# A change to a kernel

A Trainium2 kernel in Tile. Each change is traced through the code before it is run; then its result is given, and at the end why.

## The inputs

From the reference program:

~~~python
D_MODEL = 1024
BATCH = 1
SEQ = 512
DEPTH = 1
D_CONV = D_MODEL // 2
CONV_WIDTH = 31
GROUP_DIM = 64
N_HEADS = 8
N_KV_HEADS = 2
HEAD_DIM = 64
D_ATTN = N_HEADS * HEAD_DIM
D_KV = N_KV_HEADS * HEAD_DIM
WINDOW = 128
BLOCK = 128
D_IN = 2 * D_CONV + D_ATTN + 2 * D_KV
N_GROUPS = 4
EXPERTS_PER_GROUP = 8
N_EXPERTS = N_GROUPS * EXPERTS_PER_GROUP
TOP_K = 2
D_EXPERT = D_MODEL // 4
ALPHA = (2.0 * DEPTH) ** 0.25
BETA = (8.0 * DEPTH) ** -0.25
EPS = 1e-5
NEG_INF = -1e30
kernel_name = "hymba_conformer_swa_sink_hmoe_deepnorm_adaln"
_drawn_inputs = setup_inputs
def setup_inputs(seed: int = 0) -> dict:
    key = jax.random.key(seed)
    ks = jax.random.split(key, 32)
    L, D = DEPTH, D_MODEL
    nrm = lambda k, shp, s: jax.random.normal(k, shp, jnp.float32) * s
    col_scale = jnp.concatenate([
        jnp.full((2 * D_CONV,), BETA), jnp.ones((D_ATTN + D_KV,)), jnp.full((D_KV,), BETA)])
    return {
        "x": nrm(ks[0], (BATCH, SEQ, D), 1.0),
        "c": nrm(ks[1], (BATCH, D), 1.0),
        "w_ada": nrm(ks[2], (L, D, 6 * D), 0.5 * D ** -0.5),
        "b_ada": nrm(ks[3], (L, 6 * D), 0.02),
        "w_in": nrm(ks[4], (L, D, D_IN), D ** -0.5) * col_scale,
        "b_in": nrm(ks[5], (L, D_IN), 0.02),
        "conv_w": nrm(ks[6], (L, CONV_WIDTH, D_CONV), CONV_WIDTH ** -0.5),
        "conv_b": nrm(ks[7], (L, D_CONV), 0.02),
        "conv_ln_g": 1.0 + nrm(ks[8], (L, D_CONV), 0.02),
        "conv_ln_b": nrm(ks[9], (L, D_CONV), 0.02),
        "conv_out_g": 1.0 + nrm(ks[10], (L, D_CONV), 0.02),
        "sinks": nrm(ks[11], (L, N_HEADS), 0.5),
        "attn_out_g": 1.0 + nrm(ks[12], (L, D_ATTN), 0.02),
        "w_out": nrm(ks[13], (L, D_CONV + D_ATTN, D), (D_CONV + D_ATTN) ** -0.5 * BETA),
        "b_out": nrm(ks[14], (L, D), 0.02),
        "ln1_g": 1.0 + nrm(ks[15], (L, D), 0.02),
        "ln1_b": nrm(ks[16], (L, D), 0.02),
        "w_router_group": nrm(ks[17], (L, D, N_GROUPS), D ** -0.5),
        "b_router_group": nrm(ks[18], (L, N_GROUPS), 0.01),
        "w_router_expert": nrm(ks[19], (L, D, N_EXPERTS), D ** -0.5),
        "b_router_expert": nrm(ks[20], (L, N_EXPERTS), 0.01),
        "w_gate": nrm(ks[21], (L, N_EXPERTS, D, D_EXPERT), D ** -0.5 * BETA),
        "w_up": nrm(ks[22], (L, N_EXPERTS, D, D_EXPERT), D ** -0.5 * BETA),
        "w_down": nrm(ks[23], (L, N_EXPERTS, D_EXPERT, D), D_EXPERT ** -0.5 * BETA),
        "ln2_g": 1.0 + nrm(ks[24], (L, D), 0.02),
        "ln2_b": nrm(ks[25], (L, D), 0.02),
    }
def setup_inputs(seed=0):
    import zlib
    import numpy as np
    out = dict(_drawn_inputs(seed))
    spreads = {}
    factors = {'b_ada': 4.806,
     'b_in': 5.545,
     'conv_b': 7.882,
     'conv_ln_g': 8.0,
     'conv_ln_b': 8.0,
     'conv_out_g': 8.0,
     'sinks': 8.0,
     'attn_out_g': 8.0,
     'b_out': 8.0,
     'ln1_g': 2.848,
     'ln1_b': 2.85,
     'w_router_group': 4.556,
     'b_router_group': 8.0,
     'w_router_expert': 4.519,
     'b_router_expert': 8.0,
     'w_gate': 4.15,
     'w_up': 3.991,
     'w_down': 4.012,
     'ln2_g': 2.859,
     'ln2_b': 2.806}
    for name, (base, spread) in spreads.items():
        noise = np.random.default_rng([zlib.crc32(name.encode()), seed]).standard_normal(out[name].shape)
        drawn = base * np.exp(spread * noise) if base else spread * noise
        out[name] = __import__('jax').numpy.asarray(drawn.astype(out[name].dtype))
    for name, factor in factors.items():
        out[name] = (out[name] * factor).astype(out[name].dtype)
    return out
~~~

## The kernel

This version passes the check below. Parts that the changes do not touch are left out, as marked.

~~~python
from contextlib import ExitStack
import concourse.bass as bass
import concourse.tile as tile
from concourse import mybir
from concourse.masks import make_identity
from concourse._compat import with_exitstack
F32 = mybir.dt.float32
F32R = mybir.dt.float32r
BF = mybir.dt.bfloat16
I32 = mybir.dt.int32
U32 = mybir.dt.uint32
AF = mybir.ActivationFunctionType
# ... lines 13 to 15 left out
P = 128
SEQ = 512
D = 1024
NB = 4
KD = 8
NE = 32
FE = 256
DC = 512
TAPS = 31
ALPHA = 2.0 ** 0.25
# ... lines 26 to 29 left out
def hymba_block(ctx, tc, x, c, w_ada, b_ada, w_in, b_in, conv_w, conv_b, conv_ln_g, conv_ln_b,
# ... lines 31 to 37 left out
    def pool(name, bufs=1, **kw):
        return ctx.enter_context(tc.tile_pool(name=name, bufs=bufs, **kw))
    cst = pool("cst")
# ... lines 41 to 49 left out
    pc1 = p1.enter_context(tc.tile_pool(name="cst1", bufs=1, side="right"))
# ... lines 51 to 56 left out
    def pstp(name):
        return ps.tile([P, 512], F32, tag="tp", name=name, bufs=2)
    def w4(name, dt=F32):
        return pr.tile([P, D], dt, tag="w4", name=name, bufs=4)
# ... lines 61 to 64 left out
    V, S, T, G = nc.vector, nc.scalar, nc.tensor, nc.gpsimd
    class Ring:
# ... lines 67 to 77 left out
        def done(self, n=1):
            self.end += n
            self.pump()
# ... lines 81 to 85 left out
    xacc = cst.tile([P, NB, D], F32, name="xacc")
# ... lines 87 to 91 left out
    rows = {}
# ... lines 93 to 101 left out
        rows[key] = r
# ... lines 103 to 112 left out
        rows[key] = r
# ... lines 114 to 123 left out
    brb = pc1.tile([P, 40], F32, name="brb")
# ... lines 125 to 127 left out
    wr = pc1.tile([P, KD, 40], F32, name="wr")
# ... lines 129 to 131 left out
    l1g = cst.tile([P, KD], F32, name="l1g")
    later_load(l1g, ln1_g[0].rearrange("(p k) -> p k", k=KD))
    l1b = cst.tile([P, KD], F32, name="l1b")
# ... lines 135 to 171 left out
    ident = cst.tile([P, P], F32, name="ident")
# ... lines 173 to 181 left out
    on512 = pc1.tile([P, P], F32, name="on512")
# ... lines 183 to 185 left out
    triu = cst.tile([P, P], BF, name="triu")
    G.affine_select(out=triu, in_=onesb, pattern=[[1, P]], compare_op=ALU.is_gt, fill=0.0,
# ... lines 188 to 190 left out
    G.affine_select(out=maskf[:, 0:128], in_=maskf[:, 0:128], pattern=[[1, P]],
                    compare_op=ALU.is_gt, fill=BIGN, base=0, channel_multiplier=-1)
    G.affine_select(out=maskf[:, 128:256], in_=maskf[:, 128:256], pattern=[[-1, P]],
                    compare_op=ALU.is_ge, fill=BIGN, base=0, channel_multiplier=1)
    maskb = pc1.tile([P, 256], BF, name="maskb")
    G.tensor_copy(maskb, maskf)
    iota1 = cst.tile([P, 512], F32, name="iota1")
    G.iota(iota1, pattern=[[1, 512]], base=0, channel_multiplier=0, allow_small_or_imprecise_dtypes=True)
    iota0 = cst.tile([P, 32], F32, name="iota0")
    G.iota(iota0, pattern=[[1, 32]], base=0, channel_multiplier=0, allow_small_or_imprecise_dtypes=True)
    epst = cst.tile([P, 1], F32, name="epst")
    V.memset(epst, EPS)
    mhalf = cst.tile([P, 1], F32, name="mhalf")
    V.memset(mhalf, -0.5)
    s4 = cst.tile([P, NB, 2, 4], F32, name="s4")
    V.memset(s4, 1.0)
    for k in range(2):
        G.iota(s4[:, :, k, 0], pattern=[[P, NB]], base=1, channel_multiplier=1, allow_small_or_imprecise_dtypes=True)
    tp = pstp("tp_stc")
    T.transpose(tp[:, 0:24], stc, ident[0:24, 0:24])
# ... lines 211 to 213 left out
    S.activation(sil, colc[:, 0:KD], AF.Silu)
    crep = pc1.tile([P, KD, 32], F32, tag="crep", name="crep")
    V.tensor_copy(crep, sil[:, :, None].to_broadcast([P, KD, 32]))
    bsc1 = pc1.tile([P, KD], F32, name="bsc1")
    V.tensor_scalar(bsc1, colc[:, 16:24], 1.0, None, op0=ALU.add)
    col = pc1.tile([P, 64], F32, name="col")
    cw = pc1.tile([P, NB, 32], F32, name="cw")
# ... lines 221 to 223 left out
    def columns():
        tp = pstp("tp_stg")
        T.transpose(tp[:, 0:64], stg, ident[0:64, 0:64])
        V.tensor_copy(col, tp[:, 0:64])
        tp = pstp("tp_cw")
        for g in range(4):
            T.transpose(tp[:, g * 32:g * 32 + TAPS], cws[:, g * P:(g + 1) * P], ident[:TAPS, :TAPS])
        V.tensor_copy(cw[:, :, 0:TAPS], tp[:, :P].rearrange("p (g t) -> p g t", t=32)[:, :, 0:TAPS])
    xT = ph.tile([P, KD, SEQ], F32, tag="b16", name="xT", bufs=1)
    def x_t(k):
        tp = pstp("tp_x")
        for b in range(NB):
            T.transpose(tp[:, b * P:(b + 1) * P], xacc[:, b, k * P:(k + 1) * P], ident)
        (V.tensor_copy if k % 2 else S.copy)(xT[:, k, :], tp)
    def ada0(acc, a, i):
        t = ck["a0", a, i].rearrange("p (kk v n) -> p kk v n", kk=2, v=2)
# ... lines 240 to 244 left out
        RS.done()
    sh1 = pc1.tile([P, KD], F32, name="sh1")
    sc1 = pc1.tile([P, KD], F32, name="sc1")
    def finish0(acc, a):
        ms = k2("ms0")
        V.tensor_copy(ms, acc)
        pc = pstp("pc0")[:, 0:8]
# ... lines 252 to 254 left out
        ks = slice(4 * a, 4 * a + 4)
        V.tensor_add(sc1[:, ks], pv[:, 1, :], bsc1[:, ks])
        V.tensor_add(sh1[:, ks], pv[:, 0, :], colc[:, 8 + 4 * a:12 + 4 * a])
    hh = pi.tile([P, KD, SEQ], F32R, name="hh")
    hl = pi.tile([P, KD, SEQ], F32R, name="hl")
    def h_hi(k):
        S.activation(hh[:, k, :], xT[:, k, :], AF.Identity, bias=sh1[:, k:k + 1], scale=sc1[:, k:k + 1])
    def h_lo(k):
        V.tensor_scalar(xT[:, k, :], xT[:, k, :], sc1[:, k:k + 1], sh1[:, k:k + 1], op0=ALU.mult, op1=ALU.add)
# ... lines 264 to 267 left out
    vt = pm_.tile([P, NB, P], F32, name="vt")
# ... lines 269 to 275 left out
    def split(u, a):
# ... lines 277 to 280 left out
        for i, src in enumerate(srcs):
            cs = slice(i * w, (i + 1) * w)
            S.activation(hi[:, :, cs], src[:, 4 * a:4 * a + 4, :], AF.Copy)
            V.tensor_sub(lo[:, :, cs], src[:, 4 * a:4 * a + 4, :], hi[:, :, cs].bitcast(F32))
        return hi, lo
    def mm(acc, w, a):
        hi, lo = w
        for i, (l, r) in enumerate(((hi, hh), (lo, hh), (hi, hl))):
# ... lines 289 to 292 left out
    def conv_groups(gs):
        yps = {}
        def v(g, j):
            if j == 0:
                V.tensor_scalar(y[:, g, :], vp[:, g, 0:SEQ], cw[:, g, 0:1], C("cb", g), op0=ALU.mult, op1=ALU.add)
            else:
                V.scalar_tensor_tensor(y[:, g, :], vp[:, g, j:j + SEQ], cw[:, g, j:j + 1], y[:, g, :],
                                       op0=ALU.mult, op1=ALU.add)
        def p(g, j):
            if j == 1:
                yps[g] = pm_.tile([P, SEQ], F32, tag="yp", name="yp", bufs=2)
                S.activation(yps[g], vp[:, g, j:j + SEQ], AF.Copy, scale=cw[:, g, j:j + 1])
                return
            t = pm_.tile([P, SEQ], F32, tag="yt", name="yt", bufs=2)
            S.activation(t, vp[:, g, j:j + SEQ], AF.Copy, scale=cw[:, g, j:j + 1])
            G.tensor_tensor(yps[g], yps[g], t, op=ALU.add)
        def m(g):
            G.tensor_tensor(y[:, g, :], y[:, g, :], yps[g], op=ALU.add)
# ... lines 311 to 318 left out
    held = {}
    def post_ua(g, acc):
        held[g] = acc
    def post_ub(g, acc):
        sg = pm_.tile([P, 512], F32, tag="sg", name="sg", bufs=2)
        S.activation(sg, acc, AF.Sigmoid, bias=C("bu", 4 + g))
        V.scalar_tensor_tensor(vp[:, g, 30:], held[g], C("bu", g), sg, op0=ALU.add, op1=ALU.mult)
        if g % 2:
            conv_groups((g - 1, g))
        RW.done()
    def post_q(j, acc):
        S.activation(qT[:, j, :], acc, AF.Identity, bias=C("bq", j))
        if j == 3:
            RW.done(2)
    def post_k(acc):
        S.activation(kT, acc, AF.Identity, bias=C("bkv", 0))
    def post_v(acc):
        vT = pm_.tile([P, 512], F32, tag="sg", name="vT", bufs=2)
        S.activation(vT, acc, AF.Identity, bias=C("bkv", 1))
        tp = pstp("tp_v")
        for b in range(NB):
            T.transpose(tp[:, b * P:(b + 1) * P], vT[:, b * P:(b + 1) * P], ident)
        V.tensor_copy(vt.rearrange("p b c -> p (b c)"), tp)
        RW.done()
# ... lines 343 to 351 left out
    def later():
        for s in (1, 2):
            acc = psB(f"ada{s}")
            ms = bm[:, s - 1, :]
            for k in range(KD):
# ... lines 357 to 360 left out
                RS.done()
                yield
            V.tensor_add(ms, acc, ms)
            yield
            nc.sync.dma_start(modd[s - 1], ms[0:P:32, :])
            yield
    lat = later()
    def step(n):
        for _ in range(n):
            next(lat, None)
# ... lines 371 to 376 stand in the diff
    w, accs = {}, {}
    h_hi(0)
    h_hi(1)
    h_lo(0)
    w[0, 0] = split(0, 0)
    for k in (2, 3):
        h_hi(k)
# ... lines 384 to 408 left out
    for i, (u, a) in enumerate(half):
# ... lines 410 to 421 left out
    pr0 = rws.enter_context(tc.tile_pool(name="rows0", bufs=1, side="right", reuse_waits="tile"))
    row = {}
    att = ExitStack()
    pa_ = att.enter_context(tc.tile_pool(name="att", bufs=1, side="right", reuse_waits="tile"))
# ... lines 426 to 438 left out
    def exp_table():
        i = S.preload_act_table_set("natural_log_exp_and_others")
        tc.keep_in_program_order(i)
    def rstd(pm, nm, rt=None):
        if rt is None:
            rt = pa_.tile([P, 512], F32, tag="t2", name=nm, bufs=4)
        S.activation(rt, pm, AF.Ln, bias=epst)
        S.activation(rt, rt, AF.Exp, scale=-0.5)
# ... lines 447 to 450 left out
    def scores(b):
        k0 = 0 if b else 1
        keys = slice((b - 1 + k0) * P, (b + 1) * P)
        mb = maskb[:, None, k0 * P:].to_broadcast([P, 2, 256 - k0 * P])
# ... lines 455 to 466 left out
    def soft(b):
# ... lines 468 to 470 left out
        nm = pa_.tile([P, 8], F32, tag="nm", name="nm", bufs=2)
        es = pa_.tile([P, 8], F32, tag="es", name="es", bufs=2)
        rs = pa_.tile([P, 8], F32, tag="rs", name="rs", bufs=2)
        for h in range(2):
            hs = slice(4 * h, 4 * h + 4)
            for i in (2 * h, 2 * h + 1):
                V.tensor_reduce(nm[:, 2 * i:2 * i + 2], sp[i][:, :, k0 * P:], axis=AX.X, op=ALU.max)
            V.scalar_tensor_tensor(nm[:, hs], nm[:, hs], 0.125, sinkj[:, hs], op0=ALU.mult, op1=ALU.max)
            V.tensor_sub(es[:, hs], sinkj[:, hs], nm[:, hs])
            V.tensor_scalar(nm[:, hs], nm[:, hs], -1.0, None, op0=ALU.mult)
            for i in (2 * h, 2 * h + 1):
                for j in range(2):
                    q = 2 * i + j
                    S.activation(ex[:, i, j, k0 * P:], sp[i][:, j, k0 * P:], AF.Exp, bias=nm[:, q:q + 1],
                                 scale=0.125, accum_out=rs[:, q:q + 1])
            S.activation(es[:, hs], es[:, hs], AF.Exp)
        for h in range(2):
# ... lines 488 to 490 left out
            for i in (2 * h, 2 * h + 1):
                for j in range(2):
                    q = 2 * i + j
                    V.tensor_scalar(ex[:, i, j, k0 * P:], ex[:, i, j, k0 * P:], rs[:, q:q + 1], None, op0=ALU.mult)
        st_[b] = ex
    def values(b):
# ... lines 497 to 499 left out
        for kt in range(k0, 2):
            for s in range(2):
                tp = pstp("tp_p")
                for j in range(4):
                    T.transpose(tp[:, j * P:(j + 1) * P], ex[:, 2 * (j // 2) + s, j % 2, kt * P:(kt + 1) * P], ident)
                pT = pa_.tile([P, 512], F32, tag="pT", name="pT", bufs=4)
                (V.tensor_copy if s else S.copy)(pT, tp)
# ... lines 507 to 512 left out
        sq = pa_.tile([P, 512], F32, tag="t2", name="sqa", bufs=4) if b < NB - 1 else k2("sqa")
        S.activation(sq, po, AF.Square)
        st_[b] = po, sq
    def att_rms(b, rt=None):
        po, sq = st_[b]
        pm = pstp("pm")
        T.matmul(pm, bd, sq, start=True, stop=True)
        rt = rstd(pm, "rta", rt)
        for j in range(4):
            js = slice(j * P, (j + 1) * P)
            V.scalar_tensor_tensor(yA[:, j, b * P:(b + 1) * P], po[:, js], C("ag", j), rt[:, js],
                                   op0=ALU.mult, op1=ALU.mult)
    def conv_mean():
        pm = pstp("lnm")
        for g in range(4):
            T.matmul(pm, on512, y[:, g, :], start=g == 0, stop=g == 3)
        for g in range(4):
            V.tensor_sub(y[:, g, :], y[:, g, :], pm)
            S.activation(vp[:, g, 0:512], y[:, g, :], AF.Square)
    def conv_norm():
        pv = pstp("lnv")
        for g in range(4):
            T.matmul(pv, on512, vp[:, g, 0:512], start=g == 0, stop=g == 3)
# ... lines 536 to 538 left out
    def conv_silu():
        for g in range(4):
            tc.keep_in_program_order(S.activation(y[:, g, :], y[:, g, :], AF.Silu, bias=C("cbb", g), scale=C("cg", g)))
        exp_table()
        for g in range(4):
            S.activation(vp[:, g, 0:512], y[:, g, :], AF.Square)
    def conv_rms():
# ... lines 546 to 549 left out
        for g in range(4):
            rt = rstd(pms[g], "rtr")
            V.scalar_tensor_tensor(y[:, g, :], y[:, g, :], C("cog", g), rt, op0=ALU.mult, op1=ALU.mult)
# ... lines 553 to 582 left out
    values(3)
    att_rms(2)
    step(99)
    row["bo"] = pc1.tile([P, D], F32, tag="bm", name="rbo")
    nc.sync.dma_start(row["bo"], bcast(b_out[0], P))
    row["g1"] = pr0.tile([P, D], F32, tag="rw", name="rg1")
    nc.sync.dma_start(row["g1"], bcast(flat[0, 0:1024], P))
# ... lines 590 to 604 stand in the diff
    mid.close()
    att.close()
    ringB = pool("ringB", NRB, reuse_waits="tile")
    pr = rws.enter_context(tc.tile_pool(name="rows", bufs=1, side="right", reuse_waits="tile"))
    ctx.enter_context(tc.manual_schedule())
    seq = [ringW] * NRW + [ringS] * (NRS - 4) + [ringB] * NRB + [ringS] * 4
    NR = len(seq)
# ... lines 612 to 617 left out
    def load_gu(e, a):
        t = echunk(f"gu{e}_{a}").rearrange("p (m k f) -> p m k f", m=2, k=4)
        for m, w in enumerate((w_gate, w_up)):
# ... lines 621 to 625 left out
        W[e, 2] = t
    loads = []
    for q in range(8):
        for e in [8 * j + q for j in (range(4) if q else (3, 2, 1, 0))]:
            loads += [lambda e=e, a=a: load_gu(e, a) for a in range(2)] + [lambda e=e: load_dn(e)]
    def emit_loads(upto):
        while loads and nck[0] < upto:
# ... lines 633 to 663 stand in the diff
            sx[b, "st"] = small("st", 12)
            sx[b, "xh"] = pr.tile([P, D], F32, name=f"xh{b}")
        po = psA("po")
        for i, k in enumerate([4, 5, 6, 7, 0, 1, 2, 3]):
            if i in mids:
                mids[i]()
            T.matmul(po.rearrange("t (c k) -> t c k", k=4), y[:, k, b * P:(b + 1) * P], wo[k][:, :, 4 * hf:4 * hf + 4],
                     start=i == 0, stop=i == KD - 1)
        xv = sx[b, "xh"].rearrange("t (k p) -> t p k", p=P)[:, :, 4 * hf:4 * hf + 4]
        tv = xacc[:, b, :].rearrange("t (p k) -> t p k", k=KD)[:, :, 4 * hf:4 * hf + 4]
        V.tensor_tensor(xv, po.rearrange("t (c k) -> t c k", k=4), tv, op=ALU.add)
        V.bn_stats(sx[b, "st"][:, hf * 6:(hf + 1) * 6], sx[b, "xh"][:, hf * 512:(hf + 1) * 512])
    def moments(b):
        mv = small("mv", 2)
        V.bn_aggr(mv, sx[b, "st"])
        ve = small("ve", 1)
        V.tensor_scalar(ve, mv[:, 1:2], EPS, None, op0=ALU.add)
        rst = small(f"rst{b}", 1)
        G.tensor_tensor(rst, ve, mhalf, op=ALU.pow)
# ... lines 683 to 691 stand in the diff
        S.activation(xh, xh, AF.Identity, bias=sx[b, "n"][1], scale=sx[b, "n"][0])
        nc.sync.dma_start(xhd[b * P:(b + 1) * P, :], xh)
    def residual1(b):
        tv = xacc[:, b, :].rearrange("t (p k) -> t p k", k=KD)
        G.tensor_tensor(tv, sx[b, "xh"].rearrange("t (k p) -> t p k", p=P),
                        row["lg"].rearrange("t (p k) -> t p k", k=KD), op=ALU.mult)
    def transposed(b, hf):
        xh = sx[b, "xh"]
        if hf == 0:
            sx[b, "xhT"] = pr.tile([P, KD, P], F32, tag="xhT", name="xhT")
        tp = pstp("tp_h")
# ... lines 703 to 710 stand in the diff
        n = len(bs)
        b0 = bs[0]
        lg = small("lg", 40 * n).rearrange("p (b c) -> p b c", b=n)
        for i, b in enumerate(bs):
            V.scalar_tensor_tensor(lg[:, i, :], pls[:, b, :], sx[b, "n"][0], sx[b, "n"][2], op0=ALU.mult, op1=ALU.add)
        g8 = small("g8", 8 * n).rearrange("p (b c) -> p b c", b=n)
        gi = small("gi", 8 * n, U32).rearrange("p (b c) -> p b c", b=n)
        for i in range(n):
            V.max(out=g8[:, i, :], in_=lg[:, i, 0:8])
        for i in range(n):
            V.max_index(gi[:, i, :], g8[:, i, :], lg[:, i, 0:8])
        gf = small("gf", n)
        V.tensor_copy(gf, gi[:, :, 0])
        om = small("om", 4 * n).rearrange("p (b g) -> p b g", b=n)
        V.tensor_tensor(om, iota0[:, None, 0:4].to_broadcast([P, n, 4]), gf[:, :, None].to_broadcast([P, n, 4]),
                        op=ALU.not_equal)
        em = small("em", 32 * n).rearrange("p (b c) -> p b c", b=n)
        for i in range(n):
            V.scalar_tensor_tensor(em[:, i, :].rearrange("p (g e) -> p g e", g=4),
                                   om[:, i, :, None].to_broadcast([P, 4, 8]), BIGN,
                                   lg[:, i, 8:40].rearrange("p (g e) -> p g e", g=4), op0=ALU.mult, op1=ALU.add)
        e8 = small("e8", 8 * n).rearrange("p (b c) -> p b c", b=n)
        ei = small("ei", 8 * n, U32).rearrange("p (b c) -> p b c", b=n)
        for i in range(n):
            V.max(out=e8[:, i, :], in_=em[:, i, :])
        for i in range(n):
            V.max_index(ei[:, i, :], e8[:, i, :], em[:, i, :])
        ef = small("ef", 2 * n)
        V.tensor_copy(ef.rearrange("p (b k) -> p b k", b=n), ei[:, :, 0:2])
        E = Eall[:, 2 * b0:2 * (b0 + n), :]
        V.tensor_tensor(E, iota0[:, None, :].to_broadcast([P, 2 * n, 32]), ef[:, :, None].to_broadcast([P, 2 * n, 32]),
                        op=ALU.is_equal)
        Ev = E.rearrange("p (b k) e -> p b k e", k=2)
        V.tensor_add(Aall[:, b0:b0 + n, :], Ev[:, :, 0, :], Ev[:, :, 1, :])
# ... lines 745 to 752 stand in the diff
            for bb in range(b):
                T.matmul(prk[:, b, :], onesb, Aall[:, bb, :], start=False, stop=bb == b - 1, skip_group_check=True)
    def first_slots(bs):
        n = len(bs)
        b0 = bs[0]
        E = Eall[:, 2 * b0:2 * (b0 + n), :]
        Ev = E.rearrange("p (b k) e -> p b k e", k=2)
        rk = rkall[:, 2 * b0:2 * (b0 + n)]
        rt = k2("rt")[:, 0:64 * n].rearrange("p (b k e) -> p b k e", b=n, k=2)
        V.tensor_mul(rt, Ev, prk[:, b0:b0 + n, None, :].to_broadcast([P, n, 2, 32]))
        V.tensor_reduce(rk, rt.rearrange("p b k e -> p (b k) e"), axis=AX.X, op=ALU.add)
        R = R32[:, 2 * b0:2 * (b0 + n), :]
        V.tensor_tensor(R, iota0[:, None, :].to_broadcast([P, 2 * n, 32]), rk[:, :, None].to_broadcast([P, 2 * n, 32]),
                        op=ALU.is_equal)
        Lt = Ltok[:, 2 * b0:2 * (b0 + n), :]
        V.tensor_tensor(Lt, E, s4[:, b0:b0 + n, :, 0].rearrange("p b k -> p (b k)")[:, :, None]
                        .to_broadcast([P, 2 * n, 32]), op=ALU.mult)
    def slots0(bs):
        for b in bs:
            for k in range(2):
                c = 2 * b + k
                for j in range(4):
                    T.matmul(psl[j * 32:(j + 1) * 32, 0:8], R32[:, c, :], Ltok[:, c, 8 * j:8 * j + 8],
                             start=c == 0, stop=c == 7, tile_position=(0, j * 32), skip_group_check=True)
    def gates(bs):
        n = len(bs)
        b0 = bs[0]
        dd = rt_[b0]
        gs = small("gs", n)
        V.tensor_reduce(gs, dd[:, :, 0:4], axis=AX.X, op=ALU.add)
        es = small("es", n)
        V.tensor_reduce(es, dd[:, :, 4:6], axis=AX.X, op=ALU.add)
        V.tensor_mul(es, es, gs)
        V.reciprocal(es, es)
        w2 = small("w2", 2 * n).rearrange("p (b k) -> p b k", k=2)
        V.tensor_mul(w2, dd[:, :, 4:6], es[:, :, None].to_broadcast([P, n, 2]))
        V.tensor_copy(s4[:, b0:b0 + n, :, 1].bitcast(F32R), w2)
        V.tensor_sub(s4[:, b0:b0 + n, :, 2], w2, s4[:, b0:b0 + n, :, 1])
    def tables(b):
        L = pr.tile([P, 2, 4, 32], F32R, tag="L", name="L", bufs=2)
        Rs = [k2("R", F32R) for k in range(2)]
        for k in range(2):
            V.tensor_tensor(L[:, k], Eall[:, 2 * b + k, None, :].to_broadcast([P, 4, 32]),
                            s4[:, b, k, :, None].to_broadcast([P, 4, 32]), op=ALU.mult)
            V.tensor_scalar(Rs[k], iota1, rkall[:, 2 * b + k:2 * b + k + 1], None, op0=ALU.is_equal)
        def products():
            for k in range(2):
                c = 2 * b + k
                for j in range(4):
                    T.matmul(psl[j * 32:(j + 1) * 32, 8:24], R32[:, c, :], L[:, k, 1:3, 8 * j:8 * j + 8].bitcast(F32),
                             start=False, stop=c == 7, tile_position=(0, j * 32), skip_group_check=True)
                T.matmul(ptab, L[:, k].rearrange("p a e -> p (a e)"), Rs[k], start=c == 0, stop=c == 7,
                         skip_group_check=True)
        return products
    def first_rows(bs):
        n = len(bs)
        cs = slice(2 * bs[0], 2 * (bs[0] + n))
        if n > 2:
            first_rows(bs[:2])
            return first_rows(bs[2:])
        o2 = k2("o2")[:, 0:256 * n].rearrange("p (c j r) -> p c j r", j=4, r=32)
        V.tensor_tensor(o2, Eall[:, cs, :].rearrange("p c (j q) -> p c j q", q=8)[:, :, :, 0:1].to_broadcast([P, 2 * n, 4, 32]),
# ... lines 815 to 822 stand in the diff
    OH = rtt[:, 0:512].rearrange("p (b s) -> p b s", b=NB)
    Eall = rtt[:, 512:768].rearrange("p (c e) -> p c e", e=32)
# ... lines 825 to 832 stand in the diff
    psm = psB("psm")
    prk = psm[:, 0:128].rearrange("p (b e) -> p b e", b=NB)
# ... lines 835 to 867 stand in the diff
        src = xg0[k // 4][:, (k % 4) * P:(k % 4 + 1) * P]
        if k % 2:
            S.activation(xt0[:, k, :], src, AF.Identity, bias=Bc[:, k:k + 1], scale=Gc[:, k:k + 1])
        else:
# ... lines 872 to 878 stand in the diff
    V.tensor_copy(cnt, pcn)
    gu0 = psA("gu0")
    def gate_up0(ks):
        for k in ks:
            for j in range(4):
# ... lines 884 to 897 stand in the diff
    tk2 = cst.tile([P, 32], F32, name="tk2")
    gt2 = cst.tile([P, 32], F32, name="gt2")
    ixa = cst.tile([P, NS], F32, name="ixa")
    idx = cst.tile([P, NS], I32, name="idx")
# ... lines 902 to 909 stand in the diff
    mo = pool("mo", side="right", reuse_waits="tile")
    xgb, xgx = [], []
    for i in range(NX + 2):
        t = (mg if i < 4 else mo).tile([P, D], F32, name=f"xg{i}")
        (xgx if i else xgb).append(t)
    for t in xgb + xgx[:3]:
        G.memset(t, 0.0)
    def gather(slot, t, r=P):
        G.indirect_dma_start(out=t[0:r], out_offset=None, in_=xhd,
                             in_offset=bass.IndirectOffsetOnAxis(ap=idx[0:r, slot:slot + 1], axis=0),
                             bounds_check=SEQ - 1, oob_is_err=False)
# ... lines 921 to 948 stand in the diff
        nc.sync.dma_start(dbg["tk"], tk)
        nc.sync.dma_start(dbg["gt"], gt)
        nc.sync.dma_start(dbg["cnt"], cnt)
    ps1.close()
    pe = pool("pe", space=bass.MemoryType.PSUM, reuse_waits="tile")
    def psR(name):
        return pe.tile([P, 512], F32, tag="r", name=name, bufs=7)
    g2r = mo.tile([P, D], F32, name="g2r")
    nc.sync.dma_start(g2r, bcast(flat[1, 1024:2048], P))
    l1br = tmp[:, 2:4, :].rearrange("p a n -> p (a n)")
    nc.sync.dma_start(l1br, bcast(ln1_b[0], P))
    emit_loads(NR)
    sel2 = mo.tile([P, 64], F32, name="sel2")
    V.tensor_add(sel2, ident[:, 0:64], ident[:, 64:128])
    def to_xt(xg, nm="x", n=P):
        xt = xt0 if nm == "b" else mo.tile([P, KD, P], F32, name="xt" + nm)[:, :, 0:n]
        for hf in range(2):
            tp = psR("tp_g")
            for q in range(4):
                T.transpose(tp[:, q * n:(q + 1) * n], xg[0:n, (4 * hf + q) * P:(4 * hf + q + 1) * P], ident[0:n, 0:n])
            for q in range(4):
                k = 4 * hf + q
                if q < XTA:
                    S.activation(xt[:, k, :], tp[:, q * n:(q + 1) * n], AF.Identity, bias=Bc[:, k:k + 1],
                                 scale=Gc[:, k:k + 1])
                else:
                    V.tensor_scalar(xt[:, k, :], tp[:, q * n:(q + 1) * n], Gc[:, k:k + 1], Bc[:, k:k + 1],
                                    op0=ALU.mult, op1=ALU.add)
        return xt
    def one_hot(tcol):
        oh = mo.tile([P, SEQ], F32R, tag="oh", name="oh", bufs=NOH)
        V.tensor_scalar(oh, iota1, 1.0, tcol, op0=ALU.add, op1=ALU.is_equal)
        return oh
    def fold(e, eng=G):
        eng.tensor_tensor(W[e, 2], W[e, 2], g2r[:, None, :].to_broadcast([P, 2, D]), op=ALU.mult)
    def scaled(pys, gate, g2=False):
        ys = []
        for n in range(2):
            yh = mo.tile([P, 512], F32R, tag="yh", name="yh", bufs=2)
            yl = mo.tile([P, 512], F32R, tag="yl", name="yl", bufs=2)
            if g2:
                t = tmp[:, n, :]
                V.scalar_tensor_tensor(t, pys[n], gate, g2r[:, n * 512:(n + 1) * 512], op0=ALU.mult, op1=ALU.mult)
                S.copy(yh, t)
                V.tensor_sub(yl, t, yh.bitcast(F32))
            else:
                S.activation(yh, pys[n], AF.Copy, scale=gate)
                V.scalar_tensor_tensor(yl, pys[n], gate, yh.bitcast(F32), op0=ALU.mult, op1=ALU.subtract)
            ys.append((yh, yl))
        return ys
    def add(pc, b, n):
        fs = slice(n * 512, (n + 1) * 512)
        V.tensor_add(xacc[:, b, fs], xacc[:, b, fs], pc)
    def combine(oh, ys):
        for n in range(2):
            pcs = [psR("pc") for b in range(NB)]
            for i in range(2):
                for b, pc in enumerate(pcs):
                    T.matmul(pc, oh[:, b * P:(b + 1) * P], ys[n][i], start=i == 0, stop=i == 1)
            for b, pc in enumerate(pcs):
                add(pc, b, n)
    def extra(slot, e, xt):
        at = mo.tile([P, 2, P], F32, tag="at", name="at", bufs=1)
        oh = one_hot(tk[:, slot:slot + 1])
        def a_t(a, k):
            tp = psR("tp_a")
            T.transpose(tp[:, 0:P], a, ident)
            V.tensor_copy(at[:, k, :], tp[:, 0:P])
        gus = [psR("gu0"), psR("gu1")]
        for h in range(2):
            for k in range(KD):
                T.matmul(gus[h][:, 0:FE], xt[:, k, :], W[e, k // 4][:, :, k % 4, h * P:(h + 1) * P],
# ... lines 1021 to 1023 left out
            a = mo.tile([P, P], F32, tag="a", name="a", bufs=2)
            S.activation(a, gus[h][:, 0:P], AF.Silu)
            V.tensor_mul(a, a, gus[h][:, P:FE])
# ... lines 1027 to 1032 left out
        combine(oh, scaled(pys, gt[:, slot:slot + 1], e % 8 in (0, 7)))
    def extra64(e, xt):
        at = mo.tile([P, 2, P], F32, tag="at", name="at", bufs=1)
        oh = one_hot(tk2[:, e:e + 1])
        def part(h):
            gp = psR("gp2")
            for k in range(4):
                for i in range(2):
                    T.matmul(gp[i * 64:(i + 1) * 64, 0:FE], xt[:, 2 * k + i, :],
                             W[e, k // 2][:, :, (2 * k + i) % 4, h * P:(h + 1) * P],
                             start=k == 0, stop=k == 3, tile_position=(0, i * 64))
            gs = mo.tile([P, FE], F32, tag="gs2", name="gs2", bufs=2)
            S.copy(gs, gp[:, 0:FE])
            return gs
        def act(h, gs):
# ... lines 1048 to 1050 left out
            a = mo.tile([P, P], F32, tag="a", name="a", bufs=2)[:, 0:64]
            S.activation(a, ag[:, 0:64], AF.Silu)
# ... lines 1053 to 1062 left out
        combine(oh, scaled(pys, gt2[:, e:e + 1], e % 8 in (0, 7)))
# ... lines 1064 to 1081 left out
        bufs = [xgx[j], xgx[NX]]
# ... lines 1083 to 1103 left out
    def base(q, xt):
        es = [8 * j + q for j in range(4)]
        last = q == 7
        gu = pe.tile([P, 512], F32, name="gub") if q else gu0
        def gate_up(ks, js):
            for k in ks:
                for j in js:
                    T.matmul(gu[j * 32:(j + 1) * 32, :], xt[:, k, j * 32:(j + 1) * 32], W[es[j], k // 4][:, :, k % 4, :],
# ... lines 1112 to 1120 left out
        elif last:
            gate_up(range(KD), range(3))
            more(q, 3, ns[q][3])
            for b in range(NB):
                V.scalar_tensor_tensor(xacc[:, b, :], l1br, ALPHA, xacc[:, b, :], op0=ALU.mult, op1=ALU.add)
            gate_up(range(KD), [3])
            oh = one_hot(tk[:, q:q + 1])
        else:
            oh = one_hot(tk[:, q:q + 1])
# ... lines 1130 to 1138 stand in the diff
                fetch(0, j)
            gather(1, xgb[0])
            for j in (3, 2, 1):
                more(0, j, ns[0][j])
            oh = one_hot(tk[:, q:q + 1])
            nxt = None
        elif last:
# ... lines 1146 to 1148 left out
        at = mo.tile([P, 2, P], F32, name="atb")
        tp = psR("tp_a")
        for k in range(2):
            T.transpose(tp[:, k * P:(k + 1) * P], a[:, k * P:(k + 1) * P], ident)
# ... lines 1153 to 1157 left out
        return nxt, oh, scaled(pys, gt[:, q:q + 1], q in (0, 7))
    def residual(b, n):
        pc = psR("pc")
        T.matmul(pc, ident, xacc[:, b, n * 512:(n + 1) * 512], start=True, stop=False, skip_group_check=True)
# ... lines 1162 to 1179 left out
    for i, src in enumerate((ln2_g[0], ln2_b[0])):
        nc.sync.dma_start(rows2[:, i, :], bcast(src, P))
    def f_small(nm, n):
        return mo.tile([P, n], F32, tag=nm, name=nm, bufs=2)
    def f_add(b):
        G.tensor_tensor(xacc[:, b, :], xacc[:, b, :], rows2[:, 1, :], op=ALU.add)
        nc.sync.dma_start(out[b * P:(b + 1) * P, :], xacc[:, b, :])
    pcs = xt
    for b in range(NB):
        if b >= len(pcs):
            pcs.append([residual(b, n) for n in range(2)])
        st = f_small("stf", 12)
        for n in range(2):
# ... lines 1193 to 1195 left out
            V.bn_stats(st[:, n * 6:(n + 1) * 6], pc)
        mv = f_small("mvf", 2)
        V.bn_aggr(mv, st)
        ve = f_small("vef", 1)
        V.tensor_scalar(ve, mv[:, 1:2], EPS, None, op0=ALU.add)
        rst = f_small("rstf", 1)
        G.tensor_tensor(rst, ve, mhalf, op=ALU.pow)
        if b:
            f_add(b - 1)
        t = xacc[:, b, :]
        for n in range(2):
            fs = slice(n * 512, (n + 1) * 512)
            V.scalar_tensor_tensor(t[:, fs], pcs[b][n], mv[:, 0:1], rows2[:, 0, fs], op0=ALU.subtract, op1=ALU.mult)
        if b < NB - 1:
            S.activation(t, t, AF.Copy, scale=rst)
        else:
            V.scalar_tensor_tensor(t[:, 0:512], t[:, 0:512], rst, rows2[:, 1, 0:512], op0=ALU.mult, op1=ALU.add)
            S.activation(t[:, 512:D], t[:, 512:D], AF.Copy, scale=rst)
            G.tensor_tensor(t[:, 512:D], t[:, 512:D], rows2[:, 1, 512:D], op=ALU.add)
# ... lines 1215 to 1231 left out
def kernel(**inputs):
# ... lines 1233 to 1241 left out
    for i, (shape, dtype) in enumerate(_OUTS):
# ... lines 1243 to 1248 left out
~~~

## The check

Each version is built for the chip and then run in the instruction-level simulator with its race detector on. The run must end, and the outputs must be finite and agree with the reference within bounds. A version can fail by a data race, a semaphore race, a deadlock, NaN or inf, wrong values, a read of memory that it has not written, or a refusal by the build. The simulator fills memory that was never written with NaN and refuses most reads of bytes that still belong to an earlier tile. Tile gives a tile its slot at its first write; tiles of one tag take their slots in the order in which the code first writes them, while other ready work may be reordered; a deadlock over slots is found when the kernel is built.

## Change 1, to the kernel above

~~~diff
--- before.py
+++ after.py
@@ -371,6 +371,8 @@
     accA, accB = psB("ada0a"), psB("ada0b")
     for k in range(KD):
         x_t(k)
+    for b in range(NB):
+        G.tensor_scalar(xacc[:, b, :], xacc[:, b, :], ALPHA, None, op0=ALU.mult)
     for i in range(4):
         ada0(accA, 0, i)
     finish0(accA, 0)
@@ -590,15 +592,34 @@
     for o in range(4):
         t = ck["wo", o].rearrange("p (k n) -> p k n", k=2)
         G.tensor_tensor(t, t, row["g1"][:, None, :].to_broadcast([P, 2, D]), op=ALU.mult)
-    V.tensor_mul(row["bo"], row["bo"], row["g1"])
+    G.tensor_tensor(row["bo"], row["bo"], row["g1"], op=ALU.mult)
     for b in range(NB):
-        V.scalar_tensor_tensor(xacc[:, b, :], xacc[:, b, :], ALPHA, row["bo"], op0=ALU.mult, op1=ALU.add)
+        G.tensor_tensor(xacc[:, b, :], xacc[:, b, :], row["bo"], op=ALU.add)
     row["lg"] = pr0.tile([P, D], F32, tag="rw", name="rlg")
     nc.sync.dma_start(row["lg"], bcast(ln1_g[0], P))
+    S.activation(row["lg"], row["lg"], AF.Copy, scale=ALPHA)
     sh2 = cst.tile([P, KD], F32, name="sh2")
     sc2 = cst.tile([P, KD], F32, name="sc2")
     nc.sync.dma_start(sh2, flat[0, 1024:2048].rearrange("(p k) -> p k", k=KD))
     nc.sync.dma_start(sc2, flat[1, 0:1024].rearrange("(p k) -> p k", k=KD))
+    Gc = cst.tile([P, KD], F32, name="Gc")
+    Bc = cst.tile([P, KD], F32, name="Bc")
+    csb = cst.tile([P, 40], F32, name="csb")
+    V.tensor_scalar(sc2, sc2, 1.0, None, op0=ALU.add)
+    V.tensor_mul(Gc, l1g, sc2)
+    V.tensor_mul(Bc, l1b, sc2)
+    V.tensor_add(Bc, Bc, sh2)
+    pl = pstp("tp_rb")
+    for i, c_ in enumerate((Bc, Gc)):
+        for k in range(KD):
+            T.matmul(pl[0:1, i * 40:(i + 1) * 40], c_[:, k:k + 1], wr[:, k, :], start=k == 0, stop=k == KD - 1)
+    rw2 = cst.tile([1, 80], F32, name="rw2")
+    V.tensor_scalar(rw2, pl[0:1, 0:80], float(DC), None, op0=ALU.mult)
+    pl = pstp("tp_rc")
+    T.matmul(pl[:, 0:80], on512[0:1, :], rw2, start=True, stop=True)
+    V.tensor_add(brb, brb, pl[:, 0:40])
+    V.tensor_copy(csb, pl[:, 40:80])
+    V.tensor_mul(wr, wr, Gc[:, :, None].to_broadcast([P, KD, 40]))
     wo = [ck["wo", i // 2][:, (i % 2) * D:(i % 2 + 1) * D].rearrange("p (c k) -> p c k", k=KD) for i in range(KD)]
     if "yc" in dbg:
         nc.sync.dma_start(dbg["yc"], y)
@@ -633,31 +654,9 @@
             loads.pop(0)()
     emit_loads(NR - 4)
     xhd = dram.tile([SEQ, D], F32, name="xhd")
-    Gc = cst.tile([P, KD], F32, name="Gc")
-    Bc = cst.tile([P, KD], F32, name="Bc")
     Aall = cst.tile([P, NB, 32], BF, name="Aall")
     def small(nm, n, dt=F32):
-        return pr.tile([P, n], dt, tag=f"s_{nm}{n}", name=nm, bufs=2 if nm in ("mv", "ve", "rst", "nmr", "st") else 1)
-    def router_columns():
-        V.tensor_scalar(sc2, sc2, 1.0, None, op0=ALU.add)
-        V.tensor_mul(Gc, l1g, sc2)
-        V.tensor_mul(Bc, l1b, sc2)
-        V.tensor_add(Bc, Bc, sh2)
-        Bb = pr.tile([P, KD, P], F32, tag="xhT", name="Bb")
-        V.tensor_copy(Bb, Bc[:, :, None].to_broadcast([P, KD, P]))
-        return Bb
-    csb = small("csb", 40)
-    def router_weights(Bb):
-        pl = pstp("tp_rb")
-        for k in range(KD):
-            T.matmul(pl[:, 0:40], Bb[:, k, :], wr[:, k, :], start=k == 0, stop=k == KD - 1)
-        V.tensor_add(brb, brb, pl[:, 0:40])
-        V.tensor_mul(wr, wr, Gc[:, :, None].to_broadcast([P, KD, 40]))
-    def router_sums():
-        pl = pstp("tp_rc")
-        for k in range(KD):
-            T.matmul(pl[:, 0:40], on512, wr[:, k, :], start=k == 0, stop=k == KD - 1)
-        V.tensor_copy(csb, pl[:, 0:40])
+        return pr.tile([P, n], dt, tag=f"s_{nm}{n}", name=nm, bufs=2 if nm in ("mv", "ve", "nmr", "st", "dd") else 1)
     sx = {}
     def oproj(b, hf, mids={}):
         if hf == 0:
@@ -683,9 +682,7 @@
         nmr = small("nmr", 1)
         V.scalar_tensor_tensor(nmr, mv[:, 0:1], -1.0, rst, op0=ALU.mult, op1=ALU.mult)
         lgb = small(f"lgb{b}", 40)
-        nm5 = small("nm5", 1)
-        V.tensor_scalar(nm5, nmr, float(DC), None, op0=ALU.mult)
-        V.scalar_tensor_tensor(lgb, csb, nm5, brb, op0=ALU.mult, op1=ALU.add)
+        V.scalar_tensor_tensor(lgb, csb, nmr, brb, op0=ALU.mult, op1=ALU.add)
         sx[b, "n"] = rst, nmr, lgb
     def normal(b):
         xh = sx[b, "xh"]
@@ -703,8 +700,8 @@
         for q in range(4):
             T.transpose(tp[:, q * P:(q + 1) * P], xh[:, (4 * hf + q) * P:(4 * hf + q + 1) * P], ident)
         S.copy(sx[b, "xhT"][:, 4 * hf:4 * hf + 4, :].rearrange("p k t -> p (k t)"), tp)
-    def logits(b):
-        for k in range(KD):
+    def logits(b, ks=range(KD)):
+        for k in ks:
             T.matmul(pls[:, b, :], sx[b, "xhT"][:, k, :], wr[:, k, :], start=k == 0, stop=k == KD - 1)
     rt_ = {}
     def choose(bs):
@@ -745,8 +742,9 @@
         dd = small("dd", 6 * n).rearrange("p (b c) -> p b c", b=n)
         V.tensor_sub(dd[:, :, 0:4], lg[:, :, 0:4], g8[:, :, 0:1].to_broadcast([P, n, 4]))
         V.tensor_sub(dd[:, :, 4:6], e8[:, :, 0:2], e8[:, :, 0:1].to_broadcast([P, n, 2]))
-        S.activation(dd, dd, AF.Exp)
         rt_[b0] = dd
+    def exps(b):
+        S.activation(rt_[b], rt_[b], AF.Exp)
     def rank(bs):
         for b in bs:
             T.matmul(prk[:, b, :], triu, Aall[:, b, :], start=True, stop=b == 0, skip_group_check=True)
@@ -815,8 +813,8 @@
                         R32[:, cs, None, :].to_broadcast([P, 2 * n, 4, 32]), op=ALU.mult)
         ov = o2.rearrange("p (b k) j r -> p b k (j r)", k=2)
         V.tensor_add(OH[:, bs[0]:bs[0] + n, :], ov[:, :, 0, :], ov[:, :, 1, :])
-    def gather0(b):
-        for k in range(KD):
+    def gather0(b, ks=range(KD)):
+        for k in ks:
             T.matmul(xg0[k // 4][:, (k % 4) * P:(k % 4 + 1) * P], sx[b, "xh"][:, k * P:(k + 1) * P], OH[:, b, :],
                      start=b == 0 and k % 4 == 0, stop=b == NB - 1, skip_group_check=True)
     rtt = pc1.tile([P, D], F32, tag="bm", name="rtt")
@@ -825,8 +823,6 @@
     R32 = rtt[:, 768:1024].rearrange("p (c e) -> p c e", e=32)
     Ltok = pc1.tile([P, KD, 32], F32, tag="crep", name="Ltok")
     rkall = pr.tile([P, 2 * NB], F32, name="rkall")
-    Bb = router_columns()
-    S.activation(row["lg"], row["lg"], AF.Copy, scale=ALPHA)
     oproj(0, 0)
     att_rms(3, k2("rta"))
     ptab = psB("ptab")
@@ -835,33 +831,39 @@
     pcn = psm[:, 128:160]
     pls = psm[:, 192:352].rearrange("p (b c) -> p b c", b=NB)
     psl = psA("psl")[:, 0:32]
-    router_weights(Bb)
-    oproj(0, 1, {4: lambda: (router_sums(), transposed(0, 0))})
+    oproj(0, 1, {4: lambda: transposed(0, 0)})
     moments(0)
-    early = [0, 1, 2]
+    done = {}
+    def tabs(b):
+        if b >= 0:
+            slots0([b])
+            done[b]()
     for b in range(1, NB):
+        if b > 1:
+            gates([b - 2])
+            done[b - 2] = tables(b - 2)
         oproj(b, 0, {3: lambda: transposed(b - 1, 1), 6: lambda: (logits(b - 1), normal(b - 1), residual1(b - 1))})
-        if b < NB - 1:
-            oproj(b, 1, {4: lambda: transposed(b, 0)})
-        else:
-            choose(early)
-            oproj(b, 1, {4: lambda: transposed(b, 0), 6: lambda: (rank(early), first_slots(early), first_rows(early))})
+        choose([b - 1])
+        exps(b - 1)
+        oproj(b, 1, {1: lambda: tabs(b - 2), 4: lambda: transposed(b, 0), 6: lambda: (
+            rank([b - 1]), first_slots([b - 1]), first_rows([b - 1]), logits(b, range(4)) if b == NB - 1 else None)})
         moments(b)
     xg0 = [psA("xg0"), psA("xg1")]
-    gather0(0)
+    gather0(0, range(4))
     transposed(3, 1)
+    gather0(0, range(4, KD))
+    logits(3, range(4, KD))
+    normal(3)
+    choose([3])
     gather0(1)
-    logits(3)
-    choose([3])
-    normal(3)
-    gates(early)
-    done = [tables(0)]
     gather0(2)
     rank([3])
-    slots0(early)
-    done[0]()
+    exps(3)
+    S.preload_act_table_set("silu_and_others")
     first_slots([3])
     first_rows([3])
+    gates([2])
+    done[2] = tables(2)
     gather0(3)
     xt0 = cst.tile([P, KD, P], F32, name="xt0")
     for k in range(KD):
@@ -872,7 +874,6 @@
             V.tensor_scalar(xt0[:, k, :], src, Gc[:, k:k + 1], Bc[:, k:k + 1], op0=ALU.mult, op1=ALU.add)
     emit_loads(NR - 3)
     residual1(3)
-    slots0([3])
     for b in range(NB):
         T.matmul(pcn, onesb, Aall[:, b, :], start=b == 0, stop=b == NB - 1, skip_group_check=True)
     cnt = cst.tile([P, 32], I32, name="cnt")
@@ -884,14 +885,11 @@
                 T.matmul(gu0[j * 32:(j + 1) * 32, :], xt0[:, k, j * 32:(j + 1) * 32], W[8 * j, k // 4][:, :, k % 4, :],
                          start=k == 0, stop=k == KD - 1, tile_position=(0, j * 32))
     gate_up0(range(4))
-    done = tables(1)
-    done()
+    tabs(2)
     gates([3])
-    done = tables(2)
-    done()
-    done = tables(3)
+    done[3] = tables(3)
     gate_up0(range(4, KD))
-    done()
+    tabs(3)
     NS = 8 + 4 * 32
     tk = cst.tile([P, NS], F32, name="tk")
     gt = cst.tile([P, NS], F32, name="gt")
@@ -902,8 +900,6 @@
     def index(c0, c1):
         V.tensor_scalar(ixa[:, c0:c1], tk[:, c0:c1], 0.0, NOSLOT, op0=ALU.is_equal, op1=ALU.mult)
         V.scalar_tensor_tensor(idx[:, c0:c1], tk[:, c0:c1], -1.0, ixa[:, c0:c1], op0=ALU.add, op1=ALU.add)
-    V.tensor_copy(tk[:, 0:8], psl[:, 0:8])
-    index(0, 8)
     rws.close()
     p1.close()
     mg = pool("mg", side="right", reuse_waits="tile")
@@ -921,28 +917,32 @@
     for t in xgx[3:]:
         G.memset(t, 0.0)
     tmp = mo.tile([P, 4, 512], F32, name="gs")
+    a0 = mo.tile([P, FE], F32, tag="ab", name="ab")
+    S.activation(a0, gu0[:, 0:FE], AF.Silu)
     tab = tmp[:, 0:2, :].rearrange("p a n -> p (a n)")[:, 0:544]
     V.memset(tab[:, 512:544], 0.0)
     V.tensor_copy(tab[:, 0:512], ptab)
-    bsl = tmp[:, 2, 0:16]
-    V.tensor_copy(bsl, psl[:, 8:24])
-    V.tensor_add(gt[:, 0:8], bsl[:, 0:8], bsl[:, 8:16])
-    tb2 = tmp[:, 1, 128:256]
-    V.tensor_copy(tb2.rearrange("p (r c) -> p r c", r=2), tab[:, None, 32:96].to_broadcast([P, 2, 64]))
-    ps2 = pstp("tp_s2")[:, 0:P]
-    T.transpose(ps2, tb2, ident)
-    x2 = tmp[:, 1, 256:352]
-    V.tensor_copy(x2, ps2[:, 0:96])
-    V.tensor_copy(tk2, x2[:, 0:32])
-    V.tensor_add(gt2, x2[:, 32:64], x2[:, 64:96])
+    V.tensor_mul(a0, a0, gu0[:, FE:2 * FE])
     psx = pstp("tp_sx")
     for j in range(4):
         T.transpose(psx[:, j * P:(j + 1) * P], tab[:, 32 + j * P:32 + (j + 1) * P], ident)
     V.tensor_copy(tmp[:, 3, :], psx)
     xsl = tmp[:, 3, :].rearrange("p (j a e) -> p j a e", j=4, a=4)
     V.tensor_copy(tk[:, 8:NS].rearrange("p (j e) -> p j e", j=4), xsl[:, :, 0, :])
-    index(8, NS)
+    V.tensor_copy(tk[:, 0:8], psl[:, 0:8])
+    index(0, NS)
+    tb2 = tmp[:, 1, 128:256]
+    V.tensor_copy(tb2.rearrange("p (r c) -> p r c", r=2), tab[:, None, 32:96].to_broadcast([P, 2, 64]))
+    ps2 = pstp("tp_s2")[:, 0:P]
+    T.transpose(ps2, tb2, ident)
+    bsl = tmp[:, 2, 0:16]
+    V.tensor_copy(bsl, psl[:, 8:24])
+    V.tensor_add(gt[:, 0:8], bsl[:, 0:8], bsl[:, 8:16])
     V.tensor_add(gt[:, 8:NS].rearrange("p (j e) -> p j e", j=4), xsl[:, :, 1, :], xsl[:, :, 2, :])
+    x2 = tmp[:, 1, 256:352]
+    V.tensor_copy(x2, ps2[:, 0:96])
+    V.tensor_copy(tk2, x2[:, 0:32])
+    V.tensor_add(gt2, x2[:, 32:64], x2[:, 64:96])
     if "xhd" in dbg:
         nc.sync.dma_start(dbg["xhd"], xhd)
         nc.sync.dma_start(dbg["x1d"].rearrange("(b p) n -> p b n", p=P), xacc)
@@ -1130,9 +1130,10 @@
             gate_up(range(4), range(4))
             counts(q + 1)
             gate_up(range(4, KD), range(4))
-        a = mo.tile([P, FE], F32, name="ab")
-        S.activation(a, gu[:, 0:FE], AF.Silu)
-        V.tensor_mul(a, a, gu[:, FE:2 * FE])
+        a = mo.tile([P, FE], F32, tag="ab", name="ab") if q else a0
+        if q:
+            S.activation(a, gu[:, 0:FE], AF.Silu)
+            V.tensor_mul(a, a, gu[:, FE:2 * FE])
         if q == 0:
             counts(0)
             for j in (3, 2, 1, 0):
~~~

### Trace

1. Hunks in order.
- After `x_t`: G scales `xacc` by ALPHA.
- Row block: `bo` multiply and `xacc` add move to G; `lg` scaling, `Gc`, `Bc`, `csb`, `rw2` (cst), two `pstp` tiles and router row sums move ahead of `mid.close()`.
- `small`: "dd" gets two buffers, "rst" loses its entry; three router helpers go.
- `moments`: `nm5` goes.
- `logits`, `gather0` take `ks`; `exps` leaves `choose`.
- Router columns, `Bb` and the old `lg` scaling go.
- Loop: choose, rank, slots and tables run per block; `tabs`.
- Tail: order changed, `silu_and_others` preloaded.
- `tk[:, 0:8]` copy and `index` move later; `a0` (tag "ab") is computed before `ps1.close()`.

2. Is ALPHA applied once? Early: `xacc *= ALPHA`, emitted after all eight `x_t(k)` transposes, so G's write carries a WAR dependency on those reads and `xT` holds raw x. Later `xacc += row["bo"]`, with `bo` already multiplied by `g1`. The result is ALPHA·x + bo·g1, the old value. Lines 384 to 408 are partly hidden; every printed user between reads `xT`, not `xacc`. Operands are all SBUF, which GPSIMD may touch.

3. `row["lg"]` shares tag "rw" with `g1` in a one-buffer pool. Its DMA comes after G's readers of `g1` (the `wo` folds and the `bo` product), so the slot is released by instructions that need nothing later. The scale follows the DMA, and it occurs once, since the old line is removed. `residual1` still sees ALPHA·ln1_g.

4. Router algebra. Old: `csb` = (1/512)·sum(Gc·wr), multiplied by `nmr*DC`. New: for i=0, `pl[0,0:40]` = sum over k,p of Bc·wr; for i=1, `pl[0,40:80]` = sum of Gc·wr. Each eight-matmul group has its own start and is finished before the next start, so clearing bits in the bank harms no open group. `rw2` = 512 times that; then K=1, M=128, N=80 with `on512[0:1,:]`. Is `on512` 1/512? Its fill is hidden, but `conv_mean` sums 512 channels through it and subtracts directly, which fixes it at 1/512. So `brb` gains the Bc sum, `csb` holds the full Gc sum, and `lgb = csb*nmr + brb` matches. `wr` is scaled by Gc only after both sums read it. Shapes: lhsT [128,1], out [1,40]; lhsT [1,128], rhs [1,80]. Both legal; `rw2` is a VectorE read of PSUM into SBUF.

5. Who writes `l1g`, `l1b`, `wr` and `brb` before this earlier read? `later_load(l1g, ...)` is traced near the top; its body is left out. The new readers come after all attention work. No printed line puts the loads after this point.

6. psm bank (`prk`, `pcn`, `pls`): can one start clear another open group? b=1: `logits(0)` complete; then `rank([0])` start and stop. b=2: `logits(1)` complete, `rank([1])` start plus one `onesb` product. b=3, mid 6: tuple order is `rank([2])`, `first_slots`, `first_rows`, then `logits(3, range(4))`, which opens a group. Its remainder `logits(3, range(4, KD))` follows `gather0(0, ...)` and `transposed(3,1)`, which write xg and tp banks. `rank([3])` comes after. Nothing starts in psm while block 3 is half summed, and `manual_schedule` keeps emitted order. Finished groups lose only bits, not data.

7. Does half 0 of `xhT` for block 3 exist? `transposed(3, 0)` at mid 4 allocates and fills it from raw `xh[:, 0:512]`, written by `oproj(3,0)`; mid 6 consumes it. Half 1 is copied by `transposed(3,1)` before the second part, and `normal(3)` overwrites `xh` only afterwards. `gather0(3)` reads normalised `xh`.

8. psl: `tabs(-1)` at b=1 does nothing. b=2: `tabs(0)` runs c=0 with start in each of four quadrants, columns 0:8, then c=1; products write 8:24 with start False, bits clear, so c=0 overwrites and c=1 adds. b=3: `tabs(1)`. Tail: `tabs(2)`, then `tabs(3)` with stop at c=7. Only c=0 starts. ptab likewise, in its own bank. Each `Ltok`, `R32` and `rkall` comes from `first_slots([b])`, before `tables(b)`.

9. Does psl's earlier first write starve tag psA? Its buffer count is hidden. Live sets: psl with po; then psl, xg0, xg1; then gu0. The old order also held psl with xg0 and xg1, and gu0's write follows those. Slots come from a free pool, so holding psl longer adds no larger set than the old peak.

10. Buffer lifetimes. `dd`: dd0 is read by `gates([0])` before dd2; at the tail dd2 and dd3 are live, two buffers. `nmr`: two, `normal(b-1)` precedes `moments(b)`. One-buffer `choose` tiles die within the call, except `dd`. `Rs` from `k2`: between `tables(0)` and `tabs(0)` no printed k2 request falls; `rt` and `o2` come at mid 6, after the mid 1 products. In the tail `first_slots([3])` and `first_rows([3])` precede `tables(2)`, and `tables(3)` follows `tabs(2)`.

11. Engine cycles? Top of b=3: V does `gates([1])`, needing `exps(1)` on S, queued after `normal(1)`, and `choose([1])` on V, all earlier emissions. `rank` on T awaits `Aall` from an earlier `choose`. Waits point backward throughout.

12. xg0: `gather0(0, range(4))` starts bank xg0 at k=0; k=1..3 overwrite clear bits. Range 4..7 starts xg1. `OH` block 0 was written at b=1.

13. Tables: `exps(3)` precedes the silu preload; afterwards ACT runs Identity, copies and Silu. The Trainium skill says copy and identity are in every set. It does not list the name `silu_and_others`; its table is not exhaustive, so a small build risk remains.

14. Late reads: psl, ptab and gu0 are all read before `ps1.close()`. `tk[:, 0:8]` and `tk[:, 8:NS]` are both written before `index(0, NS)`; no gather is issued between. `tb2` (tmp[1,128:256]), `x2` (256:352) and tab's tail (0:32) are disjoint. `a0` is one buffer; base(0) consumes it before q=1 allocates "ab". V's multiply has one PSUM input.

15. Space: cst grows about 480 bytes for `csb` and `rw2`; pr loses the n=3 tags. The total cannot be formed from printed lines.

16. Nothing found breaks. The riskiest new access is the split `logits(3)` accumulation in the shared psm bank; `rank([2])` standing before `logits(b, range(4))` in the mid-6 tuple, with `rank([3])` after the second half, closes it. Residual doubt: the table-set name, space and hidden load timing. The forecast is a pass.

Verdict before the run: it passes the check (chance of passing: 82 in 100).

### Result

The version passed the check.

## Why change 1 passed

A near version deadlocked:

~~~text
DeadlockException: Deadlock detected!
Tile dd_2165 (needed by I-2166, InstTensorTensor from kernel.py::743) is waiting for a slot of tag 's_dd6' of pool 'rows' (bufs=1); all of that tag's slots are held by dd_2058.
If the tiles on a line above must be live at the same time, raise bufs= for their tag or give some of them another tag.
  line 1246, in kernel: with tile.TileContext(nc, **TCK) as tc:
~~~

From that version to this one:

~~~diff
--- before.py
+++ after.py
@@ -657,5 +657,5 @@
     Aall = cst.tile([P, NB, 32], BF, name="Aall")
     def small(nm, n, dt=F32):
-        return pr.tile([P, n], dt, tag=f"s_{nm}{n}", name=nm, bufs=2 if nm in ("mv", "ve", "rst", "nmr", "st") else 1)
+        return pr.tile([P, n], dt, tag=f"s_{nm}{n}", name=nm, bufs=2 if nm in ("mv", "ve", "nmr", "st", "dd") else 1)
     sx = {}
     def oproj(b, hf, mids={}):
~~~

The easiest place to break is the life of `dd`. In this version `choose` runs per block, so every call uses tag `s_dd6`. In the loop one buffer would do: `gates([0])` is emitted before `choose([1])`, and `gates([1])` before `choose([2])`. The tail differs: `choose([3])` writes its `dd` first, and `gates([2])`, the last reader of block 2's `dd`, is emitted only after `first_rows([3])`. Both are VectorE work under `tc.manual_schedule()`, so the printed order stands.

With `bufs=1` the write waits for a slot that only a later VectorE instruction can release. The near version's message says this: `dd_2165`, needed by I-2166, an InstTensorTensor like the `V.tensor_sub` into `dd`, waits for a slot of `s_dd6` with `bufs=1`, all held by `dd_2058`. The message does not name blocks; these are likely those of blocks 3 and 2. The tuple entry `"dd"` in `small` gives two slots and lets `choose([3])` proceed. Dropping `"rst"` there changes nothing, since the names passed are `f"rst{b}"`.

The older kernel was protected by its sizes: `choose(early)` had n = 3 and tag `s_dd18`, `choose([3])` had `s_dd6`. The deciding rule, that a tile waits for a free slot of its tag, comes from the message; the order comes from the code.

The trace in hindsight. The forecast was right. Step 10 decided it: "at the tail dd2 and dd3 are live, two buffers". It saw the overlap and the count that closes it, though the last step ranked the split `logits(3)` accumulation as riskier. Step 5 has one false clause: the new readers do not come after all attention work, since `att_rms(3, k2("rta"))` is emitted after them, following `oproj(0, 0)`; the forecast did not rest on it. Steps 2, 5, 9 and 15 touched left-out lines: other `xacc` users, `later_load`, the buffer count behind `psA`, and the space total. Step 13 left open whether `silu_and_others` exists. The pass settles for the build and simulator that the set name is accepted, that space suffices, and that no load or slot fault arises; it settles nothing about the chip.

To carry over. When a batched helper is split into per-block calls in a pool under a manual schedule, check whether tiles that had separate tags by size now share one, and count the calls emitted between each tile's first write and its last reader, the tail included.
